# A change to a kernel

A Trainium2 kernel in Tile. Each change is traced through the code before it is run; then its result is given, and at the end why.

## The inputs

From the reference program:

~~~python
D_MODEL = 1024
BATCH = 1
SEQ = 1024
DEPTH = 1
DEC_BATCH = 1
DEC_SEQ = 32
PAST_LEN = 1024
CHUNK = 64
D_MIX = D_MODEL
D_CONV = D_MIX // 2
CONV_WIDTH = 31
CONV_BUF = CONV_WIDTH - 1
D_HGRN = D_MIX - D_CONV
HGRN_HEADS = 4
HGRN_DK = D_HGRN // HGRN_HEADS
HGRN_DV = D_HGRN // HGRN_HEADS
D_IN = 2 * D_CONV + 4 * D_HGRN
SPLITS = (D_CONV, 2 * D_CONV, 2 * D_CONV + D_HGRN, 2 * D_CONV + 2 * D_HGRN, 2 * D_CONV + 3 * D_HGRN)
N_MEM = 256
MEM_HEADS = 4
MEM_HEAD_DIM = D_MODEL // MEM_HEADS
D_FF = 2816
EPS = 1e-6
kernel_name = 'hymba_conformer_hgrn2_streaming_step'
_first_inputs = setup_inputs
~~~

The reference program's inputs, by name, type and shape:

~~~text
x_prompt: float32 [1, 1024, 1024]
x_sample: float32 [1, 32, 1024]
mem_prompt: float32 [1, 256, 1024]
state_conv: float32 [1, 1, 30, 512]
state_hgrn: float32 [1, 1, 4, 128, 128]
cache_mem_k: float32 [1, 1, 256, 4, 256]
cache_mem_v: float32 [1, 1, 256, 4, 256]
ffn1_norm: float32 [1, 1024]
ffn1_w_gate: float32 [1, 1024, 2816]
ffn1_w_up: float32 [1, 1024, 2816]
ffn1_w_down: float32 [1, 2816, 1024]
mix_norm: float32 [1, 1024]
w_in: float32 [1, 1024, 3072]
conv_dw: float32 [1, 31, 512]
conv_dw_b: float32 [1, 512]
conv_ln_g: float32 [1, 512]
conv_ln_b: float32 [1, 512]
hgrn_lb: float32 [2, 512]
hgrn_norm: float32 [1, 4, 128]
w_out: float32 [1, 1024, 1024]
mem_norm: float32 [1, 1024]
mem_wk: float32 [1, 1024, 1024]
mem_wv: float32 [1, 1024, 1024]
xattn_norm: float32 [1, 1024]
xattn_wq: float32 [1, 1024, 1024]
xattn_wo: float32 [1, 1024, 1024]
ffn2_norm: float32 [1, 1024]
ffn2_w_gate: float32 [1, 1024, 2816]
ffn2_w_up: float32 [1, 1024, 2816]
ffn2_w_down: float32 [1, 2816, 1024]
final_norm: float32 [1024]
~~~

## The kernel

This version passes the check below. Parts that the changes do not touch are left out, as marked.

~~~python
from contextlib import ExitStack
import concourse.bass as bass
import concourse.tile as tile
from concourse import mybir
from concourse.masks import make_identity
from concourse._compat import with_exitstack
F32 = mybir.dt.float32
F32R = mybir.dt.float32r
I32 = mybir.dt.int32
AF = mybir.ActivationFunctionType
ALU = mybir.AluOpType
AX = mybir.AxisListType
PSUM = bass.MemoryType.PSUM
DRAM = bass.MemoryType.DRAM
P = 128
D = 1024
KT = D // P
NP = 1024
NS = 32
T = NP + NS
DFF = 2816
NF = DFF // P
FC = 4
NH = 4
HD = 256
NM = 256
CW = 31
CB = CW - 1
DC = 512
NCT = DC // P
UX = CB + NP + CB + NS
YX = UX - CB
EPS = 1e-6
BLK = ((0, 384), (384, 384), (768, 288))
LOOK = 2
RATE_CONV = 0.85
RATE_HEAD = 0.9
LN_STEP = 4
RATE_LAST = 1.4
LAG = 2
ORDERED = {mybir.EngineType.DVE, mybir.EngineType.PE}
@with_exitstack
def trunk(ctx: ExitStack, tc: tile.TileContext, a: dict, o: list):
    nc = tc.nc
    act, dve, pool, pe = nc.scalar, nc.vector, nc.gpsimd, nc.tensor
    (y_p, y_s, ncv_p, nhg_p, nmk, nmv, ncv_s, nhg_s) = o
    const = ctx.enter_context(tc.tile_pool(name="const", bufs=1))
    apool = ctx.enter_context(tc.tile_pool(name="apool", bufs=1))
    wpool = ctx.enter_context(tc.tile_pool(name="wpool", bufs=3))
    ps = ctx.enter_context(tc.tile_pool(name="ps", bufs=8, space=PSUM))
    dram = ctx.enter_context(tc.tile_pool(name="dram", bufs=1, space=DRAM))
    def bank(name):
        return ps.tile([P, 512], F32, tag="ps", name=name)
    ident = const.tile([P, P], F32, name="ident")
    make_identity(nc, ident)
    ones = const.tile([P, P], F32, name="ones")
    dve.memset(ones, 1.0)
    eps_t = const.tile([P, 1], F32, name="eps_t")
    dve.memset(eps_t, EPS)
    A = apool.tile([P, 2, KT, T], F32R, tag="A", name="A")
    r_t = const.tile([P, T], F32, name="r_t")
    def f32(ap):
        return ap.bitcast(F32)
    rows = [("ffn1_norm", 8), ("mix_norm", 8), ("xattn_norm", 8), ("ffn2_norm", 8), ("final_norm", 8),
            ("mem_norm", 8), ("conv_dw_b", 4), ("conv_ln_g", 4), ("conv_ln_b", 4), ("hgrn_lb", 8), ("hgrn_norm", 4)]
    nrow = sum(n for _, n in rows)
    vecs = const.tile([P, nrow], F32, name="vecs")
    dwc = const.tile([P, CW * NCT], F32, name="dwc")
    col = {nm: sum(n for _, n in rows[:i]) for i, (nm, _) in enumerate(rows)}
    lb = const.tile([P, NH], F32, name="lb")
    oml = const.tile([P, NH], F32, name="oml")
    noml = const.tile([P, NH], F32, name="noml")
    def vec_rows(t, r0, part):
        for nm, n in part:
            src = a[nm]
            if len(src.shape) == 3:
                src = src.rearrange("a b c -> (a b c)")
            elif len(src.shape) == 2:
                src = src.rearrange("a b -> (a b)")
            nc.sync.dma_start(out=t[r0:r0 + n, :], in_=src.rearrange("(r p) -> r p", p=P))
            r0 += n
    def vec_cols(t, c0, n):
        pv = bank("pv")
        pe.transpose(pv[:, :n], t, ident[:n, :n])
        dve.tensor_copy(vecs[:, c0:c0 + n], pv[:, :n])
    def other_vectors(sp):
        n0 = rows[0][1]
        vrow = sp.tile([nrow - n0, P], F32, name="vrow")
        vec_rows(vrow, 0, rows[1:])
        drow = sp.tile([CW * NCT, P], F32, name="drow")
        nc.sync.dma_start(out=drow, in_=a["conv_dw"].rearrange("a k (c p) -> (a k c) p", p=P))
        yield
        vec_cols(vrow, n0, nrow - n0)
        pd = bank("pd")
        pe.transpose(pd[:, :CW * NCT], drow, ident[:CW * NCT, :CW * NCT])
        dve.tensor_copy(dwc, pd[:, :CW * NCT])
        yield
        l0 = vecs[:, col["hgrn_lb"]:col["hgrn_lb"] + 4]
        l1 = vecs[:, col["hgrn_lb"] + 4:col["hgrn_lb"] + 8]
        mx = sp.tile([P, 4], F32, name="mx")
        dd = sp.tile([P, 2, 4], F32, name="dd")
        dve.tensor_tensor(mx, l0, l1, ALU.max)
        dve.tensor_tensor(dd[:, 0, :], l0, mx, ALU.subtract)
        dve.tensor_tensor(dd[:, 1, :], l1, mx, ALU.subtract)
        act.activation(dd, dd, AF.Exp)
        dve.tensor_tensor(mx, dd[:, 0, :], dd[:, 1, :], ALU.add)
        dve.reciprocal(mx, mx)
        dve.tensor_tensor(lb, dd[:, 0, :], mx, ALU.mult)
        dve.tensor_scalar(noml, lb, 1.0, None, ALU.subtract)
        dve.tensor_scalar(oml, noml, -1.0, None, ALU.mult)
        yield
    def gcol(nm, i):
        c = col[nm] + i
        return vecs[:, c:c + 1]
    units = []
    def unit(src, d1):
        units.append((src, d1))
        return len(units) - 1
    wraw, wsplit = {}, {}
    state = {"dma": 0, "split": 0}
    def fetch():
        j = state["dma"]
        src, d1 = units[j]
        t = wpool.tile([P, 1024], F32, tag="wraw", name=f"wraw{j}")
        w = src.shape[1] * src.shape[2]
        nc.sync.dma_start(out=t[:, :w].rearrange("p (a b) -> p a b", a=d1), in_=src)
        wraw[j] = t
        state["dma"] += 1
    def advance(i):
        while state["dma"] < min(i + LOOK + 2, len(units)):
            fetch()
            if state["dma"] - state["split"] > 1:
                split()
        while state["split"] < min(i + LOOK + 1, len(units)):
            split()
    def split(into=None):
        j = state["split"]
        if j not in wraw:
            fetch()
        t = wraw.pop(j)
        d1 = units[j][1]
        if into is None:
            hi = wpool.tile([P, 1024], F32R, tag="whi", name=f"whi{j}")
            lo = wpool.tile([P, 1024], F32R, tag="wlo", name=f"wlo{j}")
        else:
            both = into.tile([P, 2, 1024], F32R, tag="A", name=f"w{j}")
            hi, lo = both[:, 0, :], both[:, 1, :]
        act.activation(hi, t, AF.Copy)
        dve.tensor_tensor(lo, t, f32(hi), ALU.subtract)
        wsplit[j] = (hi.rearrange("p (a b) -> p a b", a=d1), lo.rearrange("p (a b) -> p a b", a=d1))
        state["split"] += 1
    def mm3(outs, lh, ll, rh, rl, start, stop):
        n = len(outs)
        for b in range(n):
            pe.matmul(outs[b], lh, rh[b], start=start, stop=False)
            pe.matmul(outs[b], lh, rl[b], start=False, stop=False)
        for b in range(n):
            pe.matmul(outs[b], ll, rh[b], start=False, stop=stop)
    side = []
    def bg(gen, rate=1.0, start=False):
        job = [gen, rate, 0.0]
        if start:
            next(gen)
        side.append(job)
        return job
    def tick():
        for job in list(side):
            job[2] += job[1]
            while job[2] >= 1.0:
                job[2] -= 1.0
                try:
                    next(job[0])
                except StopIteration:
                    side.remove(job)
                    break
    def drain(job):
        if job in side:
            for _ in job[0]:
                pass
            side.remove(job)
    def chain(*gens):
        for g in gens:
            yield from g
    def chain_after(job, gen):
        while job in side:
            yield
        yield from gen
    def proj_steps(w, mcol, rhs, ks, name, by_block=False):
        hi, lo = w
        pt = [bank(f"{name}_{b}") for b in range(3)]
        outs = [pt[b][:, :BLK[b][1]] for b in range(3)]
        def steps():
            for bs in ((0,), (1,), (2,)) if by_block else ((0, 1, 2),):
                for i, (kw, kx) in enumerate(ks):
                    rr = [rhs(kx, b) for b in bs]
                    mm3([outs[b] for b in bs], hi[:, kw, mcol:mcol + P], lo[:, kw, mcol:mcol + P],
                        [x[0] for x in rr], [x[1] for x in rr], i == 0, i == len(ks) - 1)
                    yield
        return outs, steps()
    def finish(pj):
        for _ in pj[1]:
            tick()
        return pj[0]
    def proj(*args, **kw):
        return finish(proj_steps(*args, **kw))
    def w_of(i):
        advance(i)
        return wsplit.pop(i)
    def w_now(i):
        while state["split"] <= i:
            split()
        return wsplit.pop(i)
    def a_rhs(k, b):
        c0, n = BLK[b]
        return A[:, 0, k, c0:c0 + n], A[:, 1, k, c0:c0 + n]
    ALLK = [(k, k) for k in range(KT)]
    def cols(b):
        return slice(BLK[b][0], BLK[b][0] + BLK[b][1])
    def split_to(hi, lo, src, g=None):
        if g is None:
            act.activation(hi, src, AF.Copy)
            dve.tensor_tensor(lo, src, f32(hi), ALU.subtract)
        else:
            act.activation(hi, src, AF.Copy, scale=g)
            dve.scalar_tensor_tensor(lo, src, g, f32(hi), ALU.mult, ALU.subtract)
    def split_x(x, m, nm, sl=slice(0, T)):
        split_to(A[:, 0, m, sl], A[:, 1, m, sl], x[:, m, sl], gcol(nm, m))
    def sum_sq(npool, x, m, tag="sq"):
        if m == 0:
            act.activation(r_t, x[:, m, :], AF.Square)
        else:
            sq = npool.tile([P, T], F32, tag=tag, name="sq", bufs=1)
            act.activation(sq, x[:, m, :], AF.Square)
            dve.tensor_tensor(r_t, r_t, sq, ALU.add)
    def rsqrt(r, v, s):
        dve.tensor_scalar(r.bitcast(I32), v.bitcast(I32), -0.5, float(0x5F3759DF), ALU.mult, ALU.add)
        for _ in range(3):
            dve.tensor_tensor(s, r, r, ALU.mult)
            dve.scalar_tensor_tensor(s, s, -0.5, v, ALU.mult, ALU.mult)
            dve.scalar_tensor_tensor(r, s, 1.5, r, ALU.add, ALU.mult)
    def col_sums(src, width, pc, c0=0):
        offs = [o for o in range(0, width - P + 1, P)] + ([width - P] if width % P else [])
        for j, o in enumerate(offs):
            pe.matmul(pc[:, c0 + j:c0 + j + 1], src[:, o:o + P], ones[:, 0:1], start=True, stop=True)
        return offs
    def col_root(pc, m, n):
        cv = const.tile([P, 3, 9], F32, tag="cv", name="cv", bufs=1)
        dve.tensor_scalar(cv[:, 0, :m], pc[:, :m], 1.0 / n, EPS, ALU.mult, ALU.add)
        rsqrt(cv[:, 1, :m], cv[:, 0, :m], cv[:, 2, :m])
        return [cv[:, 1, j:j + 1] for j in range(m)]
    def diags(cs, c0, w):
        out, at_ = [], c0
        for c, o in cs:
            if o + P <= at_ or o >= c0 + w:
                continue
            skip, n = at_ - o, min(o + P, c0 + w) - at_
            dg = const.tile([P, P], F32, tag="dg", name="dg", bufs=3)
            dve.tensor_scalar(dg, ident, c, None, ALU.mult)
            out.append((dg[:, skip:skip + n], at_ - c0, n))
            at_ += n
        return out
    def rows_of(dgs, w):
        pr = bank("pr")
        for dg, o, n in dgs:
            pe.matmul(pr[:, o:o + n], ones, dg, start=True, stop=True)
        return pr[:, :w]
    def spread(cs, c0, w):
        return rows_of(diags(cs, c0, w), w)
    def norm_root():
        pc = bank("pc")
        offs = col_sums(r_t, T, pc)
        cs = list(zip(col_root(pc, len(offs), D), offs))
        yield
        yield
        for c0, w in BLK:
            act.activation(r_t[:, c0:c0 + w], spread(cs, c0, w), AF.Copy)
            yield
    def kp(w, c0, n):
        return w[0].rearrange("(k p) n -> p k n", p=P)[:, :, c0:c0 + n]
    chunks = [(0, NF % FC)] if NF % FC else []
    while chunks[-1][0] + chunks[-1][1] < NF:
        chunks.append((chunks[-1][0] + chunks[-1][1], FC))
    def ffn_units(pre):
        plan = []
        for c0, n in chunks:
            gu = [(unit(kp(a[pre + "_w_gate"], f * P, P), KT), unit(kp(a[pre + "_w_up"], f * P, P), KT))
                  for f in range(c0, c0 + n)]
            wd = a[pre + "_w_down"][0][c0 * P:(c0 + n) * P, :].rearrange("(k p) n -> p k n", p=P)
            w = 1024 // n
            dn = [unit(wd[:, :, j * w:(j + 1) * w], n) for j in range((D + w - 1) // w)]
            plan.append((c0, n, gu, dn, w // P))
        return plan
    plan1 = ffn_units("ffn1")
    u_mem = {}
    for nm in ("mem_wk", "mem_wv"):
        wv = a[nm][0].rearrange("(k p) n -> p k n", p=P)
        for c in range(2):
            u_mem[nm, c] = [unit(wv[:, 2 * q:2 * q + 2, c * 512:(c + 1) * 512], 2) for q in range(4)]
    u_conv = [(unit(kp(a["w_in"], DC + c * P, P), KT), unit(kp(a["w_in"], c * P, P), KT)) for c in range(NCT)]
    HO = {"q": 2 * DC, "f": 3 * DC, "i": 4 * DC, "g": 5 * DC}
    u_head = [{kd: unit(kp(a["w_in"], HO[kd] + h * P, P), KT) for kd in "fqig"} for h in range(NH)]
    u_out = [unit(kp(a["w_out"], m * P, P), KT) for m in range(KT)]
    u_q = {}
    u_wo = {}
    def q_units(h):
        u_q[h] = [unit(kp(a["xattn_wq"], h * HD + j * P, P), KT) for j in range(2)]
    def wo_units(h):
        wv = a["xattn_wo"][0][h * HD:(h + 1) * HD, :].rearrange("(k p) n -> p k n", p=P)
        u_wo[h] = [unit(wv[:, :, j * 512:(j + 1) * 512], 2) for j in range(2)]
    q_units(0)
    for h in range(NH):
        if h:
            wo_units(h - 1)
        if h + 1 < NH:
            q_units(h + 1)
    wo_units(NH - 1)
    plan2 = ffn_units("ffn2")
    def hidden(fp, h, j, pg, pu):
        for b in range(3):
            w = BLK[b][1]
            t1 = fp.tile([P, 384], F32, tag="t1", name="t1", bufs=2)
            t2 = fp.tile([P, 384], F32, tag="t2", name="t2", bufs=2)
            dve.tensor_tensor(t1[:, :w], pg[b], r_t[:, cols(b)], ALU.mult)
            act.activation(t1[:, :w], t1[:, :w], AF.Silu)
            dve.tensor_tensor(t2[:, :w], pu[b], r_t[:, cols(b)], ALU.mult)
            dve.tensor_tensor(t2[:, :w], t1[:, :w], t2[:, :w], ALU.mult)
            split_to(h[:, 0, j, cols(b)], h[:, 1, j, cols(b)], t2[:, :w])
    def ffn_up(plan, ci, fp, first=None, job=None, start=None):
        c0, n, gu, dn, mper = plan[ci]
        h = fp.tile([P, 2, FC, T], F32R, tag="h", name="h", bufs=1)
        for j in range(n):
            gi, ui = gu[j]
            if j == 0 and start is not None:
                pg, pu = start(gi, ui)
            else:
                pg = finish(first) if j == 0 and first is not None else proj(w_of(gi), 0, a_rhs, ALLK, "pg")
                pu = proj(w_of(ui), 0, a_rhs, ALLK, "pu")
            drain(job)
            hidden(fp, h, j, pg, pu)
        return h
    class Ahead:
        def __init__(self, u, name, m0):
            self.u, self.name, self.m0, self.pj, self.done = u, name, m0, None, 0
        def made(self, m):
            if m < self.m0:
                return
            if self.pj is None:
                self.pj = proj_steps(w_of(self.u), 0, a_rhs, ALLK, self.name)
            while self.done < m:
                next(self.pj[1])
                self.done += 1
    def ffn_down(plan, ci, h, x, last=None):
        c0, n, gu, dn, mper = plan[ci]
        def h_rhs(k, b):
            return h[:, 0, k, cols(b)], h[:, 1, k, cols(b)]
        for ji, di in enumerate(dn):
            w = w_of(di)
            for jm in range(mper):
                m = ji * mper + jm
                pd = proj(w, jm * P, h_rhs, [(k, k) for k in range(n)], "pdn")
                for b in range(3):
                    dve.scalar_tensor_tensor(x[:, m, cols(b)], pd[b], 0.5, x[:, m, cols(b)], ALU.mult, ALU.add)
                if last is not None:
                    last(m)
    xd = dram.tile([KT, P, T], F32, name="xd")
    xs1 = ExitStack()
    x1p = xs1.enter_context(tc.tile_pool(name="x1p", bufs=1, side="right", reuse_waits="tile"))
    x = x1p.tile([P, KT, T], F32, name="x")
    xp0 = a["x_prompt"][0]
    xsm = a["x_sample"][0]
    xf = ExitStack()
    fp = xf.enter_context(tc.tile_pool(name="ffn1", bufs=1, reuse_waits="tile"))
    with tc.tile_pool(name="xin", bufs=1, reuse_waits="tile") as xin:
        ss = xin.tile([P, 9], F32, name="ss")
        rv = xin.tile([P, 2, 9], F32, name="rv")
        dve.memset(ss, 1.0)
        junk = xin.tile([P, D], F32, name="junk")
        g1 = xin.tile([rows[0][1], P], F32, name="g1")
        stage = []
        def load_x(*tts):
            for tt in tts:
                n = P if tt < 8 else NS
                t = xin.tile([P, D], F32, tag="xst", name="xst", bufs=5)
                nc.sync.dma_start(out=t[:n, :], in_=xp0[tt * P:(tt + 1) * P, :] if tt < 8 else xsm)
                stage.append((t, n))
        def turn(tt):
            t, n = stage[tt]
            for hf in range(2):
                px = bank("px")
                for kk in range(4):
                    k = hf * 4 + kk
                    pe.transpose(px[:, kk * P:kk * P + n], t[:n, k * P:(k + 1) * P], ident[:n, :n])
                dst = x[:, hf * 4:hf * 4 + 4, tt * P:tt * P + n]
                src = px.rearrange("p (k t) -> p k t", k=4)[:, :, :n]
                if hf:
                    act.activation(dst, src, AF.Copy)
                else:
                    dve.tensor_copy(dst, src)
        def square(tt):
            t, n = stage[tt]
            act.activation(junk[:n, :], t[:n, :], AF.Square, accum_out=ss[:n, tt:tt + 1])
        def root(b):
            bs = slice(3 * b, 3 * b + 3)
            dve.tensor_scalar(ss[:, bs], ss[:, bs], 1.0 / D, EPS, ALU.mult, ALU.add)
            rsqrt(rv[:, 0, bs], ss[:, bs], rv[:, 1, bs])
        def root_rows(b):
            cs = [(rv[:, 0, 3 * b + j:3 * b + j + 1], BLK[b][0] + j * P) for j in range(3)]
            act.activation(r_t[:, cols(b)], spread(cs, *BLK[b]), AF.Copy)
        def rest_of_x():
            for b in (1, 2):
                for tt in range(3 * b, 3 * b + 3):
                    turn(tt)
                    yield
                for k in range(KT):
                    split_x(x, k, "ffn1_norm", cols(b))
                    if k % 2:
                        yield
                for tt in range(3 * b - 3, 3 * b):
                    square(tt)
                    yield
                if b == 2:
                    root_rows(0)
                root(b - 1)
                yield
            for tt in range(6, 9):
                square(tt)
            yield
            root_rows(1)
            root(2)
            yield
            root_rows(2)
        def first_tile(gi, ui):
            pg = proj_steps(w_now(gi), 0, a_rhs, ALLK, "pg", True)
            pu = proj_steps(w_now(ui), 0, a_rhs, ALLK, "pu", True)
            for b in range(3):
                for pj in (pg, pu):
                    for _ in range(KT):
                        next(pj[1])
                        tick()
            return pg[0], pu[0]
        load_x(0)
        vec_rows(g1, 0, rows[:1])
        load_x(1, 2)
        fetch()
        load_x(3, 4)
        fetch()
        vec_cols(g1, 0, rows[0][1])
        for tt in range(3):
            turn(tt)
        for k in range(KT):
            split_x(x, k, "ffn1_norm", cols(0))
            if k == 0:
                split()
        load_x(5, 6, 7, 8)
        h = ffn_up(plan1, 0, fp, job=bg(chain(rest_of_x(), other_vectors(xin))), start=first_tile)
    memp = xs1.enter_context(tc.tile_pool(name="memp", bufs=1, side="right", reuse_waits="tile"))
    mT = memp.tile([P, 2, KT, NM], F32R, name="mT")
    fp2 = xf.enter_context(tc.tile_pool(name="ffn1b", bufs=1, reuse_waits="tile"))
    def mem_prep():
        for mt in range(2):
            t = wpool.tile([P, D], F32, tag="wraw", name="mem")
            ms = memp.tile([P, 6], F32, tag="ms", name="ms", bufs=2)
            nc.sync.dma_start(out=t, in_=a["mem_prompt"][0, mt * P:(mt + 1) * P, :])
            yield
            for hf in range(2):
                act.activation(bank("pmq"), t[:, hf * 512:(hf + 1) * 512], AF.Square, accum_out=ms[:, hf:hf + 1])
            dve.tensor_tensor(ms[:, 2:3], ms[:, 0:1], ms[:, 1:2], ALU.add)
            dve.tensor_scalar(ms[:, 3:4], ms[:, 2:3], 1.0 / D, EPS, ALU.mult, ALU.add)
            rsqrt(ms[:, 4:5], ms[:, 3:4], ms[:, 5:6])
            dve.tensor_scalar(t, t, ms[:, 4:5], None, ALU.mult)
            yield
            for hf in range(2):
                pt = bank("pmt")
                for kk in range(4):
                    pe.transpose(pt[:, kk * P:(kk + 1) * P], t[:, (hf * 4 + kk) * P:(hf * 4 + kk + 1) * P], ident)
                for kk in range(4):
                    k = hf * 4 + kk
                    split_to(mT[:, 0, k, mt * P:(mt + 1) * P], mT[:, 1, k, mt * P:(mt + 1) * P],
                             pt[:, kk * P:(kk + 1) * P], gcol("mem_norm", k))
                yield
    def last1(m):
        sum_sq(fp2, x, m)
        nc.sync.dma_start(out=xd[m], in_=x[:, m, :])
    ffn_down(plan1, 0, h, x)
    for ci in range(1, len(plan1)):
        if ci == len(plan1) - 1:
            jm = bg(mem_prep(), 0.2)
        h = ffn_up(plan1, ci, fp)
        ffn_down(plan1, ci, h, x, last1 if ci == len(plan1) - 1 else None)
    drain(jm)
    xf.close()
    kvd = dram.tile([2, 2, P, D], F32, name="kvd")
    def normed():
        for _ in range(2):
            yield
        yield from norm_root()
        jn[1] = 0.34
        for m in range(KT):
            dve.tensor_tensor(x[:, m, :], x[:, m, :], r_t, ALU.mult)
            split_x(x, m, "mix_norm")
            yield
    with tc.tile_pool(name="kvst", bufs=1, reuse_waits="tile") as kp_:
        jn = bg(normed())
        for ni, (nm, dst) in enumerate((("mem_wk", nmk), ("mem_wv", nmv))):
            for c in range(2):
                pk = [bank(f"pkv{mt}") for mt in range(2)]
                for q, ui in enumerate(u_mem[nm, c]):
                    wh, wl = w_of(ui)
                    for kk in range(2):
                        k = 2 * q + kk
                        for mt in range(2):
                            lh, ll = (mT[:, i, k, mt * P:(mt + 1) * P] for i in range(2))
                            pe.matmul(pk[mt], lh, wh[:, kk, :], start=k == 0, stop=False)
                            pe.matmul(pk[mt], lh, wl[:, kk, :], start=False, stop=False)
                            pe.matmul(pk[mt], ll, wh[:, kk, :], start=False, stop=k == KT - 1)
                        tick()
                for mt in range(2):
                    kv = kp_.tile([P, 512], F32, tag="kv", name="kv", bufs=2)
                    act.activation(kv, pk[mt], AF.Copy)
                    nc.sync.dma_start(out=dst[0, 0].rearrange("m h d -> m (h d)")[mt * P:(mt + 1) * P, c * 512:(c + 1) * 512],
                                   in_=kv)
                    nc.sync.dma_start(out=kvd[ni, mt, :, c * 512:(c + 1) * 512], in_=kv)
        drain(jn)
    xs1.close()
    mixo = ExitStack()
    mo = mixo.enter_context(tc.tile_pool(name="mixo", bufs=1, reuse_waits="tile"))
    uy = mo.tile([P, NCT, UX], F32, name="uy")
    ycv = mo.tile([P, NCT, YX], F32, name="ycv")
    with tc.tile_pool(name="heads", bufs=1, reuse_waits="tile") as hp, tc.manual_schedule(engines=ORDERED):
        def tmp(tag, bufs, name=None, dt=F32):
            return hp.tile([P, 384], dt, tag=tag, name=name or tag, bufs=bufs)
        for ct in range(NCT):
            pool.memset(uy[:, ct, 0:CB], 0.0)
        scv = hp.tile([CB, DC], F32, tag="kv", name="scv", bufs=1)
        nc.sync.dma_start(out=scv, in_=a["state_conv"][0, 0])
        m01 = r_t[:, 0:384]
        pool.memset(m01, 1.0)
        pool.memset(m01.rearrange("p (c t) -> p c t", t=64)[:, :, 0:1], 0.0)
        mf = hp.tile([P, P], F32, tag="s0", name="mf", bufs=1)
        pool.memset(mf, 1.0)
        pool.affine_select(out=mf, in_=mf, pattern=[[1, P]], compare_op=ALU.is_ge, fill=0.0, base=0,
                           channel_multiplier=-1)
        pool.memset(mf[0:64, 64:128], 0.0)
        mi = r_t[:, 384:512].bitcast(I32)
        pool.tensor_copy(mi, mf)
        zS = r_t[:, 512:640]
        pool.memset(zS, 0.0)
        at = [hp.tile([P, 3, P], F32, name=f"at{i}") for i in range(3)]
        for t in at:
            pool.memset(t, 0.0)
        glu_done = [False] * NCT
        def taps():
            left = {ct: 0 for ct in range(NCT)}
            turn_ = 0
            while left:
                ready = [ct for ct in left if glu_done[ct]][:2]
                if not ready:
                    yield
                    continue
                turn_ += 1
                ct = ready[turn_ % len(ready)]
                k = left[ct]
                w = dwc[:, k * NCT + ct:k * NCT + ct + 1]
                src = uy[:, ct, k:k + YX]
                if k == 0:
                    dve.tensor_scalar(ycv[:, ct, :], src, w, gcol("conv_dw_b", ct), ALU.mult, ALU.add)
                else:
                    dve.scalar_tensor_tensor(ycv[:, ct, :], src, w, ycv[:, ct, :], ALU.mult, ALU.add)
                left[ct] += 1
                if left[ct] == CW:
                    del left[ct]
                yield
        def staged(plan):
            for t in range(max(plan) + 1):
                for f in plan.get(t, []):
                    f()
                yield
        def layer_norm():
            YB = YX // 3
            plan, cur = {}, {}
            def sums(b, sl):
                s1, s2 = tmp("l1", 2)[:, :YB], tmp("l2", 2)[:, :YB]
                cur[b] = (s1, s2)
                dve.tensor_tensor(s1, ycv[:, 0, sl], ycv[:, 1, sl], ALU.add)
                dve.tensor_tensor(s2, ycv[:, 2, sl], ycv[:, 3, sl], ALU.add)
                dve.tensor_tensor(s1, s1, s2, ALU.add)
            def mean(b):
                cur["pm"] = bank("plm")[:, :YB]
                pe.matmul(cur["pm"], ones, cur[b][0], start=True, stop=True)
            def centre(b, sl, cts):
                s1, s2 = cur[b]
                for ct in cts:
                    dve.scalar_tensor_tensor(ycv[:, ct, sl], cur["pm"], -1.0 / DC, ycv[:, ct, sl], ALU.mult, ALU.add)
                    act.activation(s2 if ct else s1, ycv[:, ct, sl], AF.Square)
            def squares(b):
                s1, s2 = cur[b]
                dve.tensor_tensor(s1, s1, s2, ALU.add)
            def var(b):
                if b == 0:
                    cur["pc"] = bank("pc")
                cur["offs"] = col_sums(cur[b][0], YB, cur["pc"], 3 * b)
            def root():
                cur["cs"] = col_root(cur["pc"], 9, DC)
            def diag(b):
                cur["dg", b] = diags(list(zip(cur["cs"][3 * b:3 * b + 3], cur["offs"])), 0, YB)
            def rows_(b):
                cur["pr", b] = rows_of(cur["dg", b], YB)
            def scale(b, sl):
                for ct in range(NCT):
                    dve.tensor_tensor(ycv[:, ct, sl], ycv[:, ct, sl], cur["pr", b], ALU.mult)
# ... lines 611 to 626 left out
        def swish():
            for ct in range(NCT):
                act.activation(ycv[:, ct, :], ycv[:, ct, :], AF.Silu, bias=gcol("conv_ln_b", ct),
                               scale=gcol("conv_ln_g", ct))
                yield
        def fill_a():
            for ct in range(NCT):
                split_to(A[:, 0, ct, 0:NP], A[:, 1, ct, 0:NP], ycv[:, ct, 0:NP])
                split_to(A[:, 0, ct, NP:T], A[:, 1, ct, NP:T], ycv[:, ct, YX - NS:YX])
                yield
            for h in range(NH - 1):
                split_to(A[:, 0, 4 + h, :], A[:, 1, 4 + h, :], uy[:, h, 0:T])
                yield
        def last_out():
            for b in range(3):
                split_to(A[:, 0, KT - 1, cols(b)], A[:, 1, KT - 1, cols(b)], uy[:, NH - 1, cols(b)])
                yield
# ... lines 644 to 663 left out
        def new_conv():
            for nm, c0, dst in (("p", CB + NP - CB, ncv_p), ("s", UX - CB, ncv_s)):
                pt = bank("pnc")
                for ct in range(NCT):
                    pe.transpose(pt[:CB, ct * P:(ct + 1) * P], uy[:, ct, c0:c0 + CB], ident)
                nb = hp.tile([CB, DC], F32, tag="kv", name="nb", bufs=1)
                act.activation(nb, pt[:CB, :], AF.Copy)
                nc.sync.dma_start(out=dst[0, 0], in_=nb)
                yield
        drain(bg(new_conv()))
        PAIRS = [[(j * P, min(P, w - j * P)) for j in range((w + P - 1) // P)] for _, w in BLK]
        ST = {}
        def evac_f(h, pt, st):
            W = [w for _, w in BLK]
# ... lines 678 to 681 left out
            el = [hp.tile([P, 6], F32, tag="el", name="el", bufs=6) for _ in W]
# ... lines 683 to 707 left out
        def evac(kd, pt, st):
            out = st[kd] = [tmp({"q": "q", "i": "v", "g": "sg"}[kd], 3)[:, :w] for _, w in BLK]
            if kd == "i":
                for b in range(3):
                    act.activation(out[b], pt[b], AF.Copy)
                return
            for b in range(3):
# ... lines 715 to 721 left out
        def stage_a(h):
# ... lines 723 to 736 left out
            for b in range(3):
                pairs = PAIRS[b]
                nfull = sum(1 for _, n in pairs if n == P)
                for nm, src in (("tv", st["i"][b]), ("tk", st["kd"][b])):
# ... lines 741 to 743 left out
                    t = hp.tile([P, 3, P], F32, tag=nm, name=nm, bufs=3)
                    act.activation(t[:, :nfull, :], pt[:, :nfull, :], AF.Copy)
                    if nfull < len(pairs):
                        act.activation(t[:NS, nfull, :], pt[:NS, nfull, :], AF.Copy)
                    st[nm].append(t)
                yield
        def stage_b(h):
            st = ST[h]
            s0 = hp.tile([P, P], F32, tag="s0", name="s0", bufs=1)
            nc.sync.dma_start(out=s0, in_=a["state_hgrn"][0, 0, h])
            todo = {}
            def later(t, f):
                todo.setdefault(t, []).append(f)
            def chain_step(b, j, o0, n, chs, cur):
# ... lines 758 to 765 left out
                for ci, (q0, qn) in enumerate(chs):
# ... lines 767 to 769 left out
                    W = hp.tile([P, P], F32, tag="W", name="W", bufs=3)
                    S = hp.tile([P, P], F32, tag="S", name="S", bufs=2 * LAG + 1)
                    if cur["W"] is None:
                        dve.tensor_tensor(W, cur["S"], pk[ci], ALU.add)
                    else:
                        dve.scalar_tensor_tensor(W, cur["W"], cur["el"], pk[ci], ALU.mult, ALU.add)
                    act.activation(S, W, AF.Copy, scale=el)
                    cur["S"], cur["W"], cur["el"] = S, W, el
                if n < P:
                    nc.sync.dma_start(out=nhg_s[0, 0, h], in_=cur["S"])
            def outs(b, j, o0, n, chs, cur):
                if j == 0:
                    cur["on", b] = hp.tile([P, 3, P], F32, tag="on", name="on", bufs=3)
                po, on, qd = bank("po")[:, :P], cur["on", b], st["q"][b]
                for ci, (q0, qn) in enumerate(chs):
                    pe.matmul(po[q0:q0 + qn, :], qd[:, o0 + q0:o0 + q0 + qn], cur["states", b, j][ci],
                              start=True, stop=False, skip_group_check=True)
                pe.matmul(po[:n, :], at[b][:n, j, :n], st["tv"][b][:n, j, :], start=False, stop=True,
                          skip_group_check=True)
                c = 3 * b + j
                act.activation(on[:n, j, :], po[:n, :], AF.Square, accum_out=cur["sq"][:n, 0, c:c + 1])
                act.activation(on[:n, j, :], po[:n, :], AF.Copy)
            def norm(cur):
                v_, r_, u_ = (cur["sq"][:, i, :] for i in range(3))
                dve.tensor_scalar(v_, v_, 1.0 / P, EPS, ALU.mult, ALU.add)
                rsqrt(r_, v_, u_)
            def scale(b, pairs, cur):
                on = cur["on", b]
                for j, (o0, n) in enumerate(pairs):
                    c = 3 * b + j
                    act.activation(on[:n, j, :], on[:n, j, :], AF.Copy, scale=cur["sq"][:n, 1, c:c + 1])
            def back(b, pairs, cur):
                py = cur["py", b] = bank("py")
                for j, (o0, n) in enumerate(pairs):
                    pe.transpose(py[:, o0:o0 + n], cur["on", b][:n, j, :], ident[:n, :n])
            def gate(b, cur):
                c0, w = BLK[b]
                dve.scalar_tensor_tensor(uy[:, h, c0:c0 + w], cur["py", b][:, :w], gcol("hgrn_norm", h), st["g"][b],
                                         ALU.mult, ALU.mult)
            cur = {"S": zS, "W": None, "sq": hp.tile([P, 3, 9], F32, tag="st", name="st", bufs=2)}
# ... lines 810 to 860 left out
    x2p = xs2.enter_context(tc.tile_pool(name="x2p", bufs=1, side="right", reuse_waits="tile"))
    x = x2p.tile([P, KT, T], F32, name="x2")
    for m in range(KT):
        nc.sync.dma_start(out=x[:, m, :], in_=xd[m])
    with tc.tile_pool(name="outp", bufs=1, reuse_waits="tile") as op:
# ... lines 866 to 878 left out
    with tc.tile_pool(name="attn", bufs=1, reuse_waits="tile") as ap:
        Q, KV, PR, OF = {}, {}, {}, {}
        def do_q(h):
            q = Q[h] = ap.tile([P, 2, 2, T], F32R, tag="q", name="q", bufs=1)
            for j in range(2):
                pt = pq0 if h == j == 0 else proj(w_of(u_q[h][j]), 0, a_rhs, ALLK, "pq")
                for b in range(3):
                    w = BLK[b][1]
                    t = ap.tile([P, 384], F32, tag="t", name="t", bufs=2)[:, :w]
                    dve.tensor_tensor(t, pt[b], r_t[:, cols(b)], ALU.mult)
                    split_to(q[:, 0, j, cols(b)], q[:, 1, j, cols(b)], t)
        def load_kv(h, nm):
            if nm == "p":
                ksrc, vsrc = (kvd[i, :, :, h * HD:(h + 1) * HD].rearrange("c p d -> p c d") for i in range(2))
            else:
                ksrc, vsrc = (a[n][0, 0, :, h, :].rearrange("(c p) d -> p c d", p=P)
                              for n in ("cache_mem_k", "cache_mem_v"))
            kr = ap.tile([P, 2, HD], F32, tag="kr", name="kr", bufs=1)
            vr = ap.tile([P, 2, HD], F32, tag=f"vr{nm}", name="vr", bufs=1)
            nc.sync.dma_start(out=kr, in_=ksrc)
            nc.sync.dma_start(out=vr, in_=vsrc)
            return kr, vr
        def prep_kv(h, nm, kr, vr):
            kT = ap.tile([P, 2, 2, NM], F32R, tag="kT", name="kT", bufs=1)
# ... lines 903 to 907 left out
            pk3 = pk.rearrange("p (d m) -> p d m", d=2)
            act.activation(kT[:, 0], pk3, AF.Copy)
            dve.tensor_tensor(kT[:, 1], pk3, f32(kT[:, 0]), ALU.subtract)
            if nm == "p":
                vT = ap.tile([P, 2, 2, HD], F32R, tag="vT", name="vT", bufs=1)
# ... lines 913 to 915 left out
        def scores(h):
# ... lines 917 to 922 left out
            pr = PR[h] = ap.tile([P, 9, NM], F32, tag="pr", name="pr", bufs=1)
            for tt in range(9):
# ... lines 925 to 935 left out
                mx = ap.tile([P, 2], F32, tag="mx", name="mx", bufs=4)
# ... lines 937 to 943 left out
        def mix_values(h):
            vT, vs, pr = KV[h]["p"][1], KV[h]["s"][1], PR[h]
            of = OF[h] = ap.tile([P, 2, 2, T], F32R, tag="q" if h == NH - 1 else "of", name="of", bufs=1)
            for b in range(3):
                c0, w = BLK[b]
                np_ = min(w, NP - c0)
                pT = ap.tile([P, 2, 2, 384], F32R, tag="pT", name="pT", bufs=1)
                for mt in range(2):
                    pt = bank("ppt")
                    for j in range(np_ // P):
                        pe.transpose(pt[:, j * P:(j + 1) * P], pr[:, c0 // P + j, mt * P:(mt + 1) * P], ident)
                    act.activation(pT[:, 0, mt, :np_], pt[:, :np_], AF.Copy)
                    dve.tensor_tensor(pT[:, 1, mt, :np_], pt[:, :np_], f32(pT[:, 0, mt, :np_]), ALU.subtract)
                if np_ < w:
                    psT = ap.tile([P, 384], F32, tag="t", name="psT", bufs=2)[:, :2 * P].rearrange("p (a b) -> p a b", b=P)
                    pt = bank("pps")
                    for mt in range(2):
                        pe.transpose(pt[:, mt * P:(mt + 1) * P], pr[:, 8, mt * P:(mt + 1) * P], ident)
                    act.activation(psT, pt.rearrange("p (a b) -> p a b", b=P)[:, 0:2, :], AF.Copy)
                yield
                for dt_ in range(2):
# ... lines 965 to 971 left out
                    if np_ < w:
                        for mt in range(2):
                            pe.matmul(po[:, np_:w], vs[:, mt, dt_ * P:(dt_ + 1) * P], psT[:, mt, P - NS:P],
                                      start=mt == 0, stop=mt == 1, skip_group_check=True)
                    act.activation(of[:, 0, dt_, cols(b)], po[:, :w], AF.Copy)
                    dve.tensor_tensor(of[:, 1, dt_, cols(b)], po[:, :w], f32(of[:, 0, dt_, cols(b)]), ALU.subtract)
                yield
        def do_wo(h, last=None):
            of = OF[h]
            def o_rhs(k, b):
                return of[:, 0, k, cols(b)], of[:, 1, k, cols(b)]
# ... lines 983 to 999 left out
        def last_wo(m):
            split_x(x, m, "ffn2_norm")
            sum_sq(ap, x, m, "pr")
            ahead.made(m)
# ... lines 1004 to 1007 left out
    with tc.tile_pool(name="ffn2", bufs=1, reuse_waits="tile") as fp:
        gb = fp.tile([P, D], F32, name="gb")
        for hf in range(2):
            pg = bank("pgb")
            for kk in range(4):
                dg = const.tile([P, P], F32, tag="dg", name="dg", bufs=3)
                dve.tensor_scalar(dg, ident, gcol("final_norm", hf * 4 + kk), None, ALU.mult)
                pe.matmul(pg[:, kk * P:(kk + 1) * P], ones, dg, start=True, stop=True)
            act.activation(gb[:, hf * 512:(hf + 1) * 512], pg, AF.Copy)
        for ci in range(len(plan2) - 1):
            h = ffn_up(plan2, ci, fp, *((ahead.pj, jr) if ci == 0 else ()))
# ... lines 1019 to 1026 left out
        for tt in range(9):
            t0 = tt * P if tt < 8 else T - P
            pxt = [bank("pxt") for _ in range(2)]
            xt = fp.tile([P, D], F32, tag="xt", name="xt", bufs=2)
            y = fp.tile([P, D], F32, tag="y", name="y", bufs=2)
            sc = fp.tile([P, 4], F32, tag="sc", name="sc", bufs=2)
            for k in range(KT):
                pe.transpose(pxt[k // 4][:, k % 4 * P:(k % 4 + 1) * P], x[:, k, t0:t0 + P], ident)
            for hf in range(2):
                act.activation(xt[:, hf * 512:(hf + 1) * 512], pxt[hf], AF.Copy)
            py = [bank("pyt") for _ in range(2)]
            for j in range(4):
# ... lines 1039 to 1047 left out
            act.activation(xt, y, AF.Square, accum_out=sc[:, 0:1])
            dve.tensor_scalar(sc[:, 1:2], sc[:, 0:1], 1.0 / D, EPS, ALU.mult, ALU.add)
            rsqrt(sc[:, 2:3], sc[:, 1:2], sc[:, 3:4])
            dve.scalar_tensor_tensor(y, y, sc[:, 2:3], gb, ALU.mult, ALU.mult)
# ... lines 1052 to 1056 left out
_INS = ['x_prompt', 'x_sample', 'mem_prompt', 'state_conv', 'state_hgrn', 'cache_mem_k', 'cache_mem_v',
# ... lines 1058 to 1061 left out
_OUTS = [(1, 1024, 1024), (1, 32, 1024), (1, 1, 30, 512), (1, 1, 4, 128, 128), (1, 1, 256, 4, 256),
         (1, 1, 256, 4, 256), (1, 1, 30, 512), (1, 1, 4, 128, 128)]
def kernel(**inputs):
    import numpy as _np
    import concourse.bacc as _bacc
    from concourse.bass_utils import run_bass_kernel_spmd as _run
    nc = _bacc.Bacc("TRN2", target_bir_lowering=False, num_devices=1)
    arrays, args, outs = {}, {}, []
    for name in _INS:
        v = _np.ascontiguousarray(inputs[name])
        arrays[f"in_{name}"] = v
        args[name] = nc.dram_tensor(f"in_{name}", v.shape, mybir.dt.from_np(v.dtype), kind="ExternalInput").ap()
    for i, shape in enumerate(_OUTS):
        outs.append(nc.dram_tensor(f"out_{i}", shape, F32, kind="ExternalOutput").ap())
    with tile.TileContext(nc) as tc:
        trunk(tc, args, outs)
    r = _run(nc, [arrays], core_ids=[0])
    return tuple(r.results[0][f"out_{i}"] for i in range(len(_OUTS)))
~~~

## The check

Each version is built for the chip and then run in the instruction-level simulator with its race detector on. The run must end, and the outputs must be finite and agree with the reference within bounds. A version can fail by a data race, a semaphore race, a deadlock, NaN or inf, wrong values, a read of memory that it has not written, or a refusal by the build. The simulator fills memory that was never written with NaN and refuses most reads of bytes that still belong to an earlier tile. Tile gives a tile its slot at its first write; tiles of one tag take their slots in the order in which the code first writes them, while other ready work may be reordered; a deadlock over slots is found when the kernel is built. The race detector takes semaphore waits and drains, with what follows from them, as order. Queue order serves between TensorE's matmuls and transposes, except in the row-tile case below; on another engine it does not order a compute instruction's write after an earlier compute instruction's read, whatever the distance. It also counts as data races, when nothing orders them, two engines on one PSUM bank and 32-partition quadrant, reads included; two matmuls from different row tiles of one tiling mode into one bank and quadrant; and two Pool instructions in which different Q7 cores both read or both write the same 16 partitions, the cores being counted from each operand's start partition. A wait on an engine's compute instruction covers its earlier compute instructions. Most reads of SBUF or PSUM bytes last written under another tensor's name are refused, padding included.

## Change 1, to the kernel above

~~~diff
--- before.py
+++ after.py
@@ -38,6 +38,7 @@
 LN_STEP = 4
 RATE_LAST = 1.4
 LAG = 2
+START = {mybir.EngineType.DVE, mybir.EngineType.PE, mybir.EngineType.Activation}
 ORDERED = {mybir.EngineType.DVE, mybir.EngineType.PE}
 @with_exitstack
 def trunk(ctx: ExitStack, tc: tile.TileContext, a: dict, o: list):
@@ -55,8 +56,7 @@
     make_identity(nc, ident)
     ones = const.tile([P, P], F32, name="ones")
     dve.memset(ones, 1.0)
-    eps_t = const.tile([P, 1], F32, name="eps_t")
-    dve.memset(eps_t, EPS)
+    act.activation(ones[:, 0:1], ones[:, 1:2], AF.Copy)
     A = apool.tile([P, 2, KT, T], F32R, tag="A", name="A")
     r_t = const.tile([P, T], F32, name="r_t")
     def f32(ap):
@@ -370,7 +370,7 @@
     xsm = a["x_sample"][0]
     xf = ExitStack()
     fp = xf.enter_context(tc.tile_pool(name="ffn1", bufs=1, reuse_waits="tile"))
-    with tc.tile_pool(name="xin", bufs=1, reuse_waits="tile") as xin:
+    with tc.tile_pool(name="xin", bufs=1, reuse_waits="tile") as xin, tc.manual_schedule(engines=START):
         ss = xin.tile([P, 9], F32, name="ss")
         rv = xin.tile([P, 2, 9], F32, name="rv")
         dve.memset(ss, 1.0)
~~~

### Trace

1. The diff, hunk by hunk.
- Hunk 1 adds `START`, a set of DVE, PE and Activation. It touches no memory.
- Hunk 2 removes the const tile `eps_t` ([128, 1] fp32) and its DVE memset. It adds a ScalarE Copy from `ones[:, 1:2]` to `ones[:, 0:1]`.
- Hunk 3 puts the `xin` block under `tc.manual_schedule(engines=START)`. It touches the order of DVE, PE and ACT instructions, and the tags `xst` (5 slots), `ps` (8), `wraw`/`whi`/`wlo` (3 each), `dg` (3), `t1`/`t2` (2).

2. Is `AF`-style naming at fault in `START`? `mybir.EngineType.Activation` matches the queue name Activation used in the Trainium skill's "DMA: Bandwidth & Descriptors". The set has the same form as `ORDERED`.

3. Is `eps_t` still read? Every printed norm uses the immediate `EPS`, as in `dve.tensor_scalar(ss[:, bs], ss[:, bs], 1.0 / D, EPS, ...)`. Left-out lines of layer_norm, evac_f and scores cannot be checked. On the printed lines the tile is dead.

4. The new Copy. It reads column 1, written by `dve.memset(ones, 1.0)` under the same name, and writes 1.0 to column 0. Both operands are fp32 in SBUF at byte offsets 4 and 0, element-aligned and disjoint. Tile tracks memset, Copy and the later matmul readers on one tile, so DVE→ACT and ACT→PE get waits. Values are unchanged.

5. Can fixed order deadlock on `xst`? Loads 0 to 4 take five slots. `load_x(5, 6, 7, 8)` needs the slots of tiles 0 to 3, each released after `turn` and `square`. SP is not in `START`. Program order in `rest_of_x`, by tick: 1–3 turn(3,4,5), 4–7 split_x block 1, 8–10 square(0,1,2), 11 root(0), 12–14 turn(6,7,8).

6. Tick 3 is `turn(5)`, whose tile 5 needs a free slot. Slots hold tiles 0 to 4. The first release needs `square(0)`, on ACT, at tick 8:
`act.activation(junk[:n, :], t[:n, :], AF.Square, accum_out=ss[:n, tt:tt + 1])`.

7. Does `turn(5)` place an ACT instruction before `square(0)`? For `hf` = 1 it issues `act.activation(dst, src, AF.Copy)`, which reads the `px` bank filled by transposes of `stage[5]`. Ticks 4–7 add `split_to` Copies of `x[:, k, cols(1)]`, columns 384 to 767, which include tile 5's columns 640 to 767. These also precede `square(0)` on ACT.

8. The count check. `stage` is filled in order: `load_x(0)`, `load_x(1, 2)`, `load_x(3, 4)`, `load_x(5, 6, 7, 8)`, so `stage[5]` is the sixth tile of tag `xst` with `bufs=5`. For b = 1, `range(3 * b, 3 * b + 3)` is 3, 4, 5 and `range(3 * b - 3, 3 * b)` is 0, 1, 2. No square comes before `rest_of_x`; the prologue runs only `turn` for 0 to 2. So every one of tiles 0 to 4 still has its square pending when `turn(5)` is reached.

9. The cycle, with ACT held to program order:
- load of tile 5 waits for a slot of `xst`;
- the slot waits for `square(0)` (or any later square);
- `square(0)` sits on ACT behind the Copy of `turn(5)`, hf = 1;
- that Copy waits for the PE transposes of tile 5;
- those wait for the load of tile 5.
In the passing version the scheduler may move the ready `square(0)` ahead on ACT, which frees the slot. Fixing ACT to program order removes that freedom.

10. Does `manual_schedule` really hold program order? The name `ORDERED` and the staged plans in the heads block point that way. The b = 2 trip is consistent on its own: turn(6,7,8) need the slots of tiles 1, 2, 3, and `square(3)` comes after `turn(8)`. Tiles 5, 6, 7 take the slots of 0, 1, 2, so tile 8 meets the same cycle a second time.

11. Remaining places. PSUM: `pg` and `pu` hold six banks and two rotate among `px`, `pr`, `pv`, `pd`; each is evacuated right after its writer in program order, so no cycle forms there. Weights: `w_now` splits units 0 and 1, two of three slots. `dg`: three per `spread`, consumed by `rows_of` at once.

12. Weighing. The new Copy is ordered by Tile's tracking of `ones`, and `eps_t` has no printed reader. The slot cycle of step 9 holds on every schedule once ACT keeps program order, and a deadlock over slots is found at build. The forecast is a deadlock on `xst` at tile 5, before any run.

Verdict before the run: it deadlocks (chance of passing: 10 in 100).

### Result

The version deadlocked.

~~~text
DeadlockException: Deadlock detected!
Tile xst_176 (needed by I-177, InstDMACopy from kernel.py::384) is waiting for a slot of tag 'xst' (without tag= or offset=, a tile's tag is its name) of pool 'xin' (bufs=5); all of that tag's slots are held by xst_102, xst_105, xst_107, xst_111, xst_113.
Tile wraw5_586 (needed by I-587, InstDMACopy from kernel.py::126) is waiting for a slot of tag 'wraw' of pool 'wpool' (bufs=3); all of that tag's slots are held by wraw2_572, wraw3_574, wraw4_580.
If the tiles on a line above must be live at the same time, raise bufs= for their tag or give some of them another tag.
  line 1076, in kernel: with tile.TileContext(nc) as tc:
~~~

## Trying a fix

Step 9 found it. `xst_176`, loaded by I-177, is its tile 5; `xst_102` to `xst_113` are tiles 0 to 4. `wraw5_586` follows: the splits freeing `wraw2_572`, `wraw3_574` and `wraw4_580` queue on the blocked ACT. Squares must precede the turns needing their slots.

~~~diff
--- before.py
+++ after.py
@@ -409,4 +409,7 @@
         def rest_of_x():
             for b in (1, 2):
+                for tt in range(3 * b - 3, 3 * b):
+                    square(tt)
+                    yield
                 for tt in range(3 * b, 3 * b + 3):
                     turn(tt)
@@ -416,7 +419,4 @@
                     if k % 2:
                         yield
-                for tt in range(3 * b - 3, 3 * b):
-                    square(tt)
-                    yield
                 if b == 2:
                     root_rows(0)
~~~

Squares 0 to 2 free slots for tiles 5 to 7 before `turn(5)`; square 3 frees tile 8's before `turn(8)`. Three ticks move, the total stays. Block 1's splits end at tick 10, before its matmuls after tick 16; block 2's end at tick 21, before those after tick 32. No buffer grows. Tracing reached the context's exit, so no executed line missed `eps_t`. A later ACT cycle or race that the deadlock hid remains the risk; a pass is likely. Chance of passing: 88 in 100.

The patched version passed the check.

The run confirms that squaring each group before the next turns removes the slot cycle at tiles 5 and 8; no chip ran it. Three square ticks move in each of the loop's two trips, six in all. The patch cures the fault and keeps the change whole; only the written order differs: ScalarE now squares tiles 0 to 2 before its half of the turns of tiles 3 to 5, and tiles 3 to 5 before its half of the turns of tiles 6 to 8. "Squares must precede the turns needing their slots" holds with `bufs=5`; enough slots would remove that need. No other printed place needs mending.

## Why change 1 failed

A tile waits for a free slot of its tag, as the message says, and a slot of `xst` stays held until `turn` and `square` have both read its tile. These lines stand in the passing kernel too; there ScalarE was free to run the ready `square(0)` early. The message does not state that `manual_schedule` keeps program order; the result implies it.

On a chip. The build stops while the instructions are being ordered, so no program exists and nothing reaches a chip.

The trace in hindsight. Steps 6 to 9 decided it.

Step 10, "The b = 2 trip is consistent on its own", is false, as the rest of that step itself shows: with five slots tile 8 needs the slot of tile 3, and `square(3)` follows `turn(8)`.

Step 11, "`w_now` splits units 0 and 1", is false: the prologue's `split()` at `k == 0` splits unit 0, and `w_now` splits unit 1 only.

Steps 2 and 10 rested on guesses, the enum name and the effect of `manual_schedule`; the result bears both out. Step 3 rested on left-out lines; the patched version also lacks `eps_t` and passed.

To carry over. When a change puts a block under `manual_schedule` for an engine, find for each tag used there the first instruction on that engine that depends on a new tile. With `bufs` slots, the reads that free a slot for that tile must not stand behind that instruction on the engine, directly or through what they wait for. A load on an engine left free may stand earlier in the code, as those of tiles 5 to 8 do in the patched version, and simply wait for its slot.
